# A change to a kernel

A Trainium2 kernel in Tile for eight cores. Each change is traced through the code before it is run; then its result is given, and at the end why.

## The inputs

From the reference program:

~~~python
D_MODEL = 1024
BATCH = 1
SEQ = 1024
DEPTH = 1
CTX_LEN = 256
GRID_W = 64
FOURIER_GROUPS = 4
FOURIER_GROUP_DIM = 128
FOURIER_WIDTH = FOURIER_GROUPS * FOURIER_GROUP_DIM
MLA_HEADS = 8
QK_NOPE_DIM = 64
QK_ROPE_DIM = 32
V_HEAD_DIM = 64
Q_LORA_RANK = 256
KV_LORA_RANK = 128
MIX_WIDTH = FOURIER_WIDTH + MLA_HEADS * V_HEAD_DIM
KV_COL = FOURIER_WIDTH + Q_LORA_RANK
IN_WIDTH = FOURIER_WIDTH + Q_LORA_RANK + KV_LORA_RANK + QK_ROPE_DIM
D_FF = -(-8 * D_MODEL // (3 * 256)) * 256
ROPE_BASE = 10000.0
NORM_EPS = 1e-6
Q_BLOCK = 128
kernel_name = "hybrid_fnet_mla_dit_block"
_drawn_inputs = setup_float32
def setup_float32(seed: int = 0) -> dict:
    key = jax.random.key(0)
    ks = jax.random.split(key, 20)
    f32 = jnp.float32
    def w(k, shape, fan_in):
        return jax.random.normal(k, shape, f32) * fan_in ** -0.5
    def gain(k, shape):
        return 1.0 + 0.1 * jax.random.normal(k, shape, f32)
    return {
        "x": jax.random.normal(ks[0], (BATCH, SEQ, D_MODEL), f32),
        "c": jax.random.normal(ks[1], (BATCH, D_MODEL), f32),
        "ctx": jax.random.normal(ks[2], (BATCH, CTX_LEN, D_MODEL), f32),
        "c_ctx": jax.random.normal(ks[3], (D_MODEL,), f32),
        "w_ada": w(ks[4], (DEPTH, D_MODEL, 6 * D_MODEL), D_MODEL),
        "b_ada": 0.02 * jax.random.normal(ks[5], (DEPTH, 6 * D_MODEL), f32),
        "g_pre_mix": gain(ks[6], (DEPTH, D_MODEL)),
        "g_post_mix": gain(ks[7], (DEPTH, D_MODEL)),
        "g_pre_ffn": gain(ks[8], (DEPTH, D_MODEL)),
        "g_post_ffn": gain(ks[9], (DEPTH, D_MODEL)),
        "w_in": w(ks[10], (DEPTH, D_MODEL, IN_WIDTH), D_MODEL),
        "g_q_a": gain(ks[11], (DEPTH, Q_LORA_RANK)),
        "w_q_b": w(ks[12], (DEPTH, Q_LORA_RANK, MLA_HEADS * (QK_NOPE_DIM + QK_ROPE_DIM)), Q_LORA_RANK),
        "g_kv_a": gain(ks[13], (DEPTH, KV_LORA_RANK)),
        "w_kv_b": w(ks[14], (DEPTH, KV_LORA_RANK, MLA_HEADS * (QK_NOPE_DIM + V_HEAD_DIM)), KV_LORA_RANK),
        "w_fourier": w(ks[15], (DEPTH, FOURIER_GROUPS, FOURIER_GROUP_DIM, FOURIER_GROUP_DIM), FOURIER_GROUP_DIM),
        "w_out": w(ks[16], (DEPTH, MIX_WIDTH, D_MODEL), MIX_WIDTH),
        "w_gate": w(ks[17], (DEPTH, D_MODEL, D_FF), D_MODEL),
        "w_up": w(ks[18], (DEPTH, D_MODEL, D_FF), D_MODEL),
        "w_down": w(ks[19], (DEPTH, D_FF, D_MODEL), D_FF),
    }
def setup_float32(seed=0):
    import zlib
    import numpy as np
    out = dict(_drawn_inputs(seed))
    spreads = {}
    factors = {'ctx': 4.186, 'g_q_a': 8.0}
    for name, (base, spread) in spreads.items():
        noise = np.random.default_rng([zlib.crc32(name.encode()), seed]).standard_normal(out[name].shape)
        drawn = base * np.exp(spread * noise) if base else spread * noise
        out[name] = __import__('jax').numpy.asarray(drawn.astype(out[name].dtype))
    for name, factor in factors.items():
        out[name] = (out[name] * factor).astype(out[name].dtype)
    return out
def setup_inputs():
    return {k: jnp.asarray(v).astype(jnp.bfloat16) for k, v in setup_float32(0).items()}
~~~

## The kernel

This version passes the check below. Lines that stand in the diff are not repeated here, as marked.

~~~python
import math
from contextlib import ExitStack
import numpy as np
import ml_dtypes
import concourse.bass as bass
from concourse import mybir
from concourse.libnrt import PhysicalAddress, get_dma_mask_from_physical, logical_to_physical_core_id
BF = mybir.dt.bfloat16
F32 = mybir.dt.float32
ACT = mybir.ActivationFunctionType
ALU = mybir.AluOpType
AX = mybir.AxisListType
ALL = ("core_a", "core_b", "hbm")
RG = [list(range(8))]
EPS = 1e-6
T, D, F = 1024, 1024, 2816
KT = 8
NF = F // 256
# ... lines 19 to 24 stand in the diff
        "w_up": (None, None, "hbm"),
        "w_down": (None, "hbm", None),
    }
def _tables():
    bf = ml_dtypes.bfloat16
    t = np.arange(T)
    ang = 2 * np.pi * ((t[:, None] * t[None, :]) % T) / T
    cs = np.cos(ang) / math.sqrt(T)
    sn = np.sin(ang) / math.sqrt(T)
    dft = np.zeros((8, 128, 8, 256), np.float32)
    for r in range(8):
        for k in range(8):
            dft[r, :, k, 0:128] = cs[k * 128:(k + 1) * 128, r * 128:(r + 1) * 128]
            dft[r, :, k, 128:256] = sn[k * 128:(k + 1) * 128, r * 128:(r + 1) * 128]
    c = np.arange(128)
    ac = 2 * np.pi * ((c[:, None] * c[None, :]) % 128) / 128
    cdft = np.concatenate([np.cos(ac), -np.sin(ac)], axis=1) / math.sqrt(128)
    half = 8
    inv = 10000.0 ** (-np.arange(half, dtype=np.float64) / half)
    row, col = t // 64, t % 64
    ar, acol = row[:, None] * inv[None], col[:, None] * inv[None]
# ... lines 46 to 57 stand in the diff
    ph = _phys(arm, r)
    pa = PhysicalAddress.from_phys(ph)
    return dict(pid=pa.pnc, routing_id=pa.rid, dma_engine_mask=get_dma_mask_from_physical(arm.pa.phys, ph))
def _engines(arm, src, dst):
    return bin(get_dma_mask_from_physical(_phys(arm, src), _phys(arm, dst))).count("1")
def kernel(tc, ins, outs):
    nc = tc.nc
# ... lines 65 to 75 stand in the diff
    def sb(shape, dt, name, **k):
        return sp.tile(shape, dt, name=name, **k)
    def psA(name, dt=F32):
        return ps.tile([128, 1024], dt, name=name, tag="A", bufs=2)
    def psB(name, dt=F32):
# ... lines 81 to 149 stand in the diff
        replica_groups=RG,
        shared_outs=[modall[:], kvT[:], K[64:96, :], Q[0:96, :], U[:], m8[:], attn[:], h2P[:], yrecv[:], o_all[:]],
        sems=12))
    (s_mod, s_kv, s_q, s_u, s_m8, s_at, s_h2, s_y, s_o0, s_o1, s_o2, s_o3) = cc.sems
# ... lines 154 to 192 stand in the diff
    for h in range(2):
        pxt = psB("pxt", BF)
# ... lines 195 to 207 stand in the diff
    S.copy(flat(cT[:]), pct[:, 0:256])
# ... lines 209 to 244 stand in the diff
    cosb, sinb = rope[:, 0:32], rope[:, 32:64]
    t1 = sb([128, 32], F32, "t1")
    t2 = sb([128, 2, 2, 8], F32, "t2")
    kr4 = pkv[:, 128:160].rearrange("p (a h e) -> p a h e", a=2, h=2)
    sn4 = sinb.rearrange("p (a h e) -> p a h e", a=2, h=2)
    V.tensor_tensor(t1[:], pkv[:, 128:160], cosb, ALU.mult)
# ... lines 251 to 282 stand in the diff
        P.matmul(pqr[:, 0:256], lhsT=qaT[:, k, :], rhs=wq3[:, k, :, 64:96], start=(k == 0), stop=(k == 1))
    pqn = psB("pqn")
    for k in range(2):
        P.matmul(pqn[:], lhsT=qaT[:, k, :], rhs=wq3[:, k, :, 0:64], start=(k == 0), stop=(k == 1))
    qs = sb([128, 8, 96], BF, "qs")
    rq = st[:, 9:10]
    S.activation(qs[:, :, 0:64], pqn[:].rearrange("p (h c) -> p h c", c=64), ACT.Copy, scale=rq)
    qt1 = sb([128, 8, 32], F32, "qt1")
    qt2 = sb([128, 8, 2, 2, 8], F32, "qt2")
    csr = sb([128, 64], F32, "csr")
    V.tensor_scalar(csr[:], rope[:], rq, None, ALU.mult)
    pr3 = pqr[:, 0:256].rearrange("p (h c) -> p h c", c=32)
    V.tensor_tensor(qt1[:], pr3, csr[:, 0:32].unsqueeze(1).to_broadcast([128, 8, 32]), ALU.mult)
    sn5 = csr[:, 32:64].rearrange("p (a b e) -> p a b e", a=2, b=2)
    q5 = pr3.rearrange("p h (a b e) -> p h a b e", a=2, b=2)
    for b in range(2):
        V.tensor_tensor(qt2[:, :, :, b, :], q5[:, :, :, 1 - b, :],
                        sn5[:, :, b, :].unsqueeze(1).to_broadcast([128, 8, 2, 8]), ALU.mult)
# ... lines 301 to 307 stand in the diff
        for h in range(4):
            P.transpose(pqt[0:96, h * 128:(h + 1) * 128], qs[:, 4 * h2 + h, :], ident)
# ... lines 310 to 319 stand in the diff
    wo = ins["w_out"][0].rearrange("(k p) c -> p k c", p=128)
    wg = ins["w_gate"][0].rearrange("(k p) c -> p k c", p=128)
    wu = ins["w_up"][0].rearrange("(k p) c -> p k c", p=128)
    wd = ins["w_down"][0].rearrange("(k p) c -> p k c", p=128)
    def load_gu(i):
        f, n = GCH[i]
        SY.dma_start(out=gate[i][:], in_=wg[:, :, f * 128:(f + n) * 128])
        SY.dma_start(out=up[i][:], in_=wu[:, :, f * 128:(f + n) * 128])
# ... lines 328 to 337 stand in the diff
    kflat = flat(kvT[:])
    pka, pkb, pkc2 = psB("pka"), psB("pkb"), psB("pkc2")
    for pk_, o, n, eng in ((pka, 0, 512, V.tensor_copy), (pkb, 512, 512, S.copy), (pkc2, 1024, 256, V.tensor_copy)):
        P.matmul(pk_[0:64, 0:n], lhsT=wkv[:, 0:64], rhs=kflat[:, o:o + n], start=True, stop=True)
        eng(K[0:64, o:o + n], pk_[0:64, 0:n])
    pv = psA("pv")
    for j in range(10):
        P.matmul(pv[:, j * 64:(j + 1) * 64], lhsT=kflat[:, j * 128:(j + 1) * 128], rhs=wkv[:, 64:128],
                 start=(j == 0 or j == 8), stop=True, skip_group_check=True)
    S.copy(Vt[:, :, 0:64], pv[:, 0:640].rearrange("p (j c) -> p j c", c=64))
    mdft = sb([128, 4, 256], BF, "mdft")
    fA = sb([128, 4, 256], BF, "fA")
    mixT = sb([128, KT, 128], BF, "mixT")
    def f_weights(g2):
        pmc = psB("pmc")
        for gg in range(2):
            for q in range(2):
                P.matmul(pmc[:, gg * 256 + q * 128:gg * 256 + (q + 1) * 128], lhsT=cdft[:, q * 128:(q + 1) * 128],
                         rhs=wf[:, g2 * 2 + gg, :], start=True, stop=True)
        V.tensor_copy(flat(mdft[:, g2 * 2:g2 * 2 + 2, :]), pmc[:])
    def f_time(g):
        pf = psB("pf")
        for r in range(8):
            P.matmul(pf[:, 0:256], lhsT=U[:, r, g * 128:(g + 1) * 128], rhs=dft[:, r, :], start=(r == 0), stop=(r == 7))
        V.tensor_copy(fA[:, g, :], pf[:, 0:256])
    def f_chan():
        pf2 = psB("pf2")
        for g in range(4):
            for q in range(2):
                P.matmul(pf2[:, g * 128:(g + 1) * 128], lhsT=mdft[:, g, q * 128:(q + 1) * 128],
                         rhs=fA[:, g, q * 128:(q + 1) * 128], start=(q == 0), stop=(q == 1))
        S.copy(flat(mixT[:, 0:4, :]), pf2[:])
    cc.wait_inc(s_q, i_q, acquire=[Q[0:96, :]])
    sc = (64 + 32) ** -0.5
    mx1 = sb([128, 8], F32, "mx1")
    mx2 = sb([128, 8], F32, "mx2")
    mxb = sb([128, 8], BF, "mxb")
    rec = sb([128, 8], F32, "rec")
    mine_at = sb([128, 8, 64], BF, "mine_at")
    V.memset(mx2[:], -3.0e38)
    pr2s = {}
    reds = {}
    def s_tile(t):
        qq = Q[0:96, t * 128:(t + 1) * 128]
        pa = psA("pa")
        for o in (0, 512):
            P.matmul(pa[:, o:o + 512], lhsT=qq, rhs=K[0:96, o:o + 512], start=True, stop=True)
        pr2 = psB("pr2")
        P.matmul(pr2[:, 0:256], lhsT=qq, rhs=K[0:96, 1024:1280], start=True, stop=True)
        reds[t] = (pa, pr2)
    def s_max(t, assist):
        pa, pr2 = reds[t]
        if assist:
            sc_ = sb([128, 1280], BF, "scopy", bufs=2)
            S.copy(sc_[:, 0:1024], pa[:])
            S.copy(sc_[:, 1024:1280], pr2[:, 0:256])
            V.tensor_scalar(sc_[:], sc_[:], 1.0, -3.0e38, ALU.mult, ALU.max, accum_out=mx1[:, t:t + 1])
        else:
            V.tensor_reduce(mx1[:, t:t + 1], pa[:], AX.X, ALU.max)
            V.tensor_reduce(mx2[:, t:t + 1], pr2[:, 0:256], AX.X, ALU.max)
    def max_row(g):
        V.tensor_tensor(mxb[:, 4 * g:4 * g + 4], mx1[:, 4 * g:4 * g + 4], mx2[:, 4 * g:4 * g + 4], ALU.max)
        pmr = psB("pmr")
        for i in range(4):
            t = 4 * g + i
            P.matmul(pmr[96:128, i * 128:(i + 1) * 128], lhsT=mxb[:, t:t + 1].to_broadcast([128, 32]), rhs=nident,
                     start=True, stop=True, tile_position=(0, 96))
        S.copy(Q[96:97, g * 512:(g + 1) * 512], pmr[96:97, :])
    pos, pes = {}, {}
    def st_tile(g, j):
        pst = psB("pst")
        P.matmul(pst[:], lhsT=K[0:97, j * 128:(j + 1) * 128], rhs=Q[0:97, g * 512:(g + 1) * 512], start=True, stop=True)
        pe = sb([128, 512], BF, "pexp", bufs=6)
        S.activation(pe[:], pst[:], ACT.Exp, scale=sc)
        pes[(g, j)] = pe
    def pv_tile(g, j):
        if j == 0:
            pos[g] = psB("po")
        po, pe = pos[g], pes[(g, j)]
        for i in range(4):
            P.matmul(po[:, i * 65:(i + 1) * 65], lhsT=pe[:, i * 128:(i + 1) * 128],
                     rhs=Vt[:, j, :], start=(j == 0 and i == 0), stop=(j == 9), skip_group_check=True)
    def finish(g):
        po3 = pos[g][:, 0:260].rearrange("p (h c) -> p h c", c=65)
        V.reciprocal(rec[:, 4 * g:4 * g + 4], po3[:, :, 64])
        V.tensor_tensor(mine_at[:, 4 * g:4 * g + 4, :], po3[:, :, 0:64],
                        rec[:, 4 * g:4 * g + 4].unsqueeze(2).to_broadcast([128, 4, 64]), ALU.mult)
    def run(g, seq):
        for it in seq.split():
            i = int(it[1:])
            if it[0] == "j":
                st_tile(g, i)
            elif it[0] == "p":
                pv_tile(g, i)
            else:
                s_tile(i)
                s_max(i, False)
    for t in range(4):
# ... lines 436 to 457 stand in the diff
    f_weights(0)
    run(1, "j3 p1 j4 p2")
    f_weights(1)
    run(1, "j5 p3 j6 p4")
    f_time(1)
    run(1, "j7 p5 j8 p6 j9 p7 p8 p9")
    finish(1)
    i_at = cc.remote_dma_broadcast_einops(attn[:], mine_at[:], remote_sem=s_at, rearrange="R p S c -> S p R c")
    S.copy(gate[1][0:1, 0, 0:1], mine_at[0:1, 7, 0:1])
    load_gu(1)
# ... lines 468 to 478 stand in the diff
    f_time(3)
    f_chan()
    pys = [psA("py0"), psA("py1")]
    def wo_mm(n, ks):
        for k in ks:
            P.matmul(pys[n][:, 0:512], lhsT=mixT[:, k, :], rhs=wout[k // 4][:, k % 4, n * 512:(n + 1) * 512],
                     start=(k == 0), stop=(k == KT - 1))
    for n in range(2):
        wo_mm(n, range(4))
    cc.wait_inc(s_at, i_at, acquire=[attn[:]])
    for h in range(2):
        pat = psB("pat", BF)
        for i in range(2):
            P.transpose(pat[:, i * 128:(i + 1) * 128], flat(attn[:, 4 * h + 2 * i:4 * h + 2 * i + 2, :]), ident)
        (V.tensor_copy, S.copy)[h](flat(mixT[:, 4 + 2 * h:6 + 2 * h, :]), pat[:, 0:256])
    for n in range(2):
        wo_mm(n, range(4, 8))
    x1 = sb([128, D], F32, "x1")
    yg = sb([128, D], F32, "yg", tag="tmp")
    jk = sb([128, 512], F32, "jk", tag="jq")
    HS = [slice(n * 512, (n + 1) * 512) for n in range(2)]
    def two_rstd(slot, a, b):
        G.tensor_scalar(a, a, EPS, None, ALU.add)
        G.tensor_scalar(slot, b, a, None, ALU.add)
        G.tensor_tensor(slot, slot, mhalf[:], ALU.pow)
    for n in range(2):
# ... lines 505 to 517 stand in the diff
        S.activation(jk[:], x1[:, HS[n]], ACT.Square, scale=D ** -0.5, accum_out=st[:, 14 + n:15 + n])
    two_rstd(st[:, 16:17], st[:, 14:15], st[:, 15:16])
    g_rows(Gf, 2)
    warm(4)
    xh2 = sb([128, D], BF, "xh2", tag="xh")
    V.tensor_scalar(xh2[:, HS[0]], x1[:, HS[0]], st[:, 16:17], None, ALU.mult)
    S.activation(xh2[:, HS[1]], x1[:, HS[1]], ACT.Copy, scale=st[:, 16:17])
    h2T = sb([128, KT, 128], BF, "h2T", tag="hT")
    for h in range(2):
        px2 = psB("px2", BF)
        for kk in range(4):
            k = 4 * h + kk
            P.transpose(px2[:, kk * 128:(kk + 1) * 128], xh2[:, k * 128:(k + 1) * 128], ident)
# ... lines 531 to 541 stand in the diff
    down = [sb([128, n, D], BF, f"down{f}", tag=tg) for (f, n), tg in zip(DCH, ("w8a", "w8b", "w6"))]
    V.tensor_copy(down[0][0:1, 0, 0:1], h2T[0:1, 3, 0:1])
    for i, (f, n) in enumerate(DCH):
        SY.dma_start(out=down[i][:], in_=wd[:, f:f + n, :])
    hm = sb([128, 2, NF, 128], BF, "hm")
    def gu(t, f0, n):
        src = (h2T, h2P)[t]
        pg_, pu_ = psB("pg_"), psB("pu_")
        for dst, w in ((pg_, gate), (pu_, up)):
            for i in range(n):
                f = f0 + i
                for k in range(KT):
                    P.matmul(dst[:, i * 128:(i + 1) * 128], lhsT=w[f // 4][:, k, (f % 4) * 128:(f % 4 + 1) * 128],
                             rhs=src[:, k, :], start=(k == 0), stop=(k == KT - 1))
        sg = sb([128, 512], F32, "sg", bufs=2)
        S.activation(sg[:, 0:n * 128], pg_[:, 0:n * 128], ACT.Silu)
        V.tensor_tensor(flat(hm[:, t, f0:f0 + n, :]), sg[:, 0:n * 128], pu_[:, 0:n * 128], ALU.mult)
    gu(0, 0, 4)
    gu(1, 0, 4)
    gu(1, 4, 4)
    gu(1, 8, 3)
    gu(0, 4, 4)
    def dn(t, py_, n):
        for f in range(NF):
            P.matmul(py_[:, 0:512], lhsT=hm[:, t, f, :], rhs=down[f // 4][:, f % 4, HS[n]],
                     start=(f == 0), stop=(f == NF - 1 and t == 1))
    ysend = sb([128, D], BF, "ysend", tag="xT")
    for n in range(2):
        pyp = psA("pyp")
        dn(1, pyp, n)
        (V.tensor_copy, S.copy)[n](ysend[:, HS[n]], pyp[:, 0:512])
    gu(0, 8, 3)
    for arm in tc.SwitchCoreId([ET.Pool], n=128):
        cc.remote_dma(yrecv[:], ysend[:], remote_sem=s_y, **_route(arm, (arm.logical % 8) ^ 1))
    cc.wait_inc(s_y, 16, acquire=[yrecv[:]])
    yg2 = sb([128, D], F32, "yg2", tag="tmp")
    for n in range(2):
        py2 = psA("py2")
        dn(0, py2, n)
        P.matmul(py2[:, 0:512], lhsT=ident, rhs=yrecv[:, HS[n]], start=False, stop=True)
        S.activation(jk[:], py2[:, 0:512], ACT.Square, scale=D ** -0.5, accum_out=st[:, 18 + n:19 + n])
        V.tensor_tensor(yg2[:, HS[n]], py2[:, 0:512], Gf[:, HS[n]], ALU.mult)
    two_rstd(st[:, 20:21], st[:, 18:19], st[:, 19:20])
    o_sb = [sb([128, 512], BF, f"o_sb{n}") for n in range(2)]
    osems = ((s_o0, s_o1), (s_o2, s_o3))
    for n in range(2):
        V.scalar_tensor_tensor(o_sb[n][:], yg2[:, HS[n]], st[:, 20:21], x1[:, HS[n]], ALU.mult, ALU.add)
    o3 = out[0].rearrange("(r p) f -> p r f", p=128)
    for n in range(2):
        hs = HS[n]
        for arm in tc.SwitchCoreId([ET.Pool, ET.SP], n=128):
            me = arm.logical % 8
            if me:
                cc.remote_dma(o_all[:, me - 1, hs], o_sb[n][:], remote_sem=osems[n][me // 4], **_route(arm, 0))
            else:
                SY.dma_start(out=out[0, 0:128, hs], in_=o_sb[n][:])
                cc.wait_inc(osems[n][0], sum(_engines(arm, r, 0) for r in range(1, 4)), acquire=[o_all[:, 0:3, hs]])
                SY.dma_start(out=o3[:, 1:4, hs], in_=o_all[:, 0:3, hs])
                cc.wait_inc(osems[n][1], sum(_engines(arm, r, 0) for r in range(4, 8)), acquire=[o_all[:, 3:7, hs]])
                SY.dma_start(out=o3[:, 4:8, hs], in_=o_all[:, 3:7, hs])
    cc_stack.close()
    stack.close()
~~~

## The check

Each version is built for the chip and then run in the instruction-level simulator with its race detector on. The run must end, and the outputs must be finite and agree with the reference within bounds. A version can fail by a data race, a semaphore race, a deadlock, NaN or inf, wrong values, a read of memory that it has not written, or a refusal by the build. The simulator fills memory that was never written with NaN and refuses most reads of bytes that still belong to an earlier tile. Tile gives a tile its slot at its first write; tiles of one tag take their slots in the order in which the code first writes them, while other ready work may be reordered; a deadlock over slots is found when the kernel is built.

## Change 1, to the kernel above

~~~diff
--- before.py
+++ after.py
@@ -19,6 +19,9 @@
 def input_shard_spec():
     return {
         "x": (None, ALL, None),
+        "c": (None, ALL),
+        "c_ctx": (ALL,),
+        "w_ada": (None, ALL, None),
         "ctx": (None, ALL, None),
         "w_kv_b": (None, None, ALL),
         "w_gate": (None, None, "hbm"),
@@ -46,12 +49,9 @@
     cos32 = np.concatenate([np.cos(ar), np.cos(ar), np.cos(acol), np.cos(acol)], 1)
     sin32 = np.concatenate([-np.sin(ar), np.sin(ar), -np.sin(acol), np.sin(acol)], 1)
     rope = np.concatenate([cos32, sin32], 1).reshape(8, 128, 64).astype(np.float32)
-    sel = np.zeros((8, 4, 128), np.float32)
-    for i, r in enumerate((0, 1, 6, 7)):
-        sel[r, i, :] = 1.0
     ident = np.eye(128, dtype=np.float32)
     consts = np.concatenate([ident, -ident, cdft], axis=1)
-    return (dft.reshape(8, 128, 2048).astype(bf), consts.astype(bf), rope, sel.reshape(8, 512).astype(bf))
+    return (dft.reshape(8, 128, 2048).astype(bf), consts.astype(bf), rope)
 def _phys(arm, r):
     return logical_to_physical_core_id(arm.logical - arm.logical % 8 + r, arm.node_id_4, trn_type="TRN2")
 def _route(arm, r):
@@ -65,11 +65,10 @@
     out = outs[0]
     V, S, G, P, SY = nc.vector, nc.scalar, nc.gpsimd, nc.tensor, nc.sync
     ET = mybir.EngineType
-    dft_np, const_np, rope_np, sel_np = _tables()
+    dft_np, const_np, rope_np = _tables()
     dft_d = nc.inline_tensor(dft_np, name="dft_tab")
     const_d = nc.inline_tensor(const_np, name="const_tab")
     rope_d = nc.inline_tensor(rope_np, name="rope_tab")
-    sel_d = nc.inline_tensor(sel_np, name="sel_tab")
     stack = ExitStack()
     sp = stack.enter_context(tc.sbuf_pool(name="sb", bufs=1))
     ps = stack.enter_context(tc.psum_pool(name="ps", bufs=1))
@@ -81,69 +80,73 @@
         return ps.tile([128, 512 if dt == F32 else 1024], dt, name=name, tag="B", bufs=4)
     def flat(ap):
         return ap.rearrange("p a b -> p (a b)")
-    rowsA = sb([16, 128], BF, "rowsA")
-    rowsB = sb([96, 128], BF, "rowsB")
+    cin = sb([128, 2], BF, "cin")
+    rowsB = sb([83, 128], BF, "rowsB")
     consts = sb([128, 512], BF, "consts")
     ident, nident, cdft = consts[:, 0:128], consts[:, 128:256], consts[:, 256:512]
     x_sb = sb([128, D], BF, "x_sb")
     ctx_sb = sb([32, D], BF, "ctx_sb")
-    a1 = sb([128, KT, 256], BF, "a1", tag="tmp")
-    a2 = sb([128, KT, 512], BF, "a2", tag="w8a")
-    w_kv = sb([128, KT, 160], BF, "w_kv")
-    w_q = sb([128, KT, 256], BF, "w_q")
-    w_u = sb([128, KT, 512], BF, "w_u", tag="w8b")
+    a1 = sb([128, 2048], BF, "a1", tag="tmp")
+    a2 = sb([128, 4096], BF, "a2", tag="w8a")
+    w_qkv = [sb([128, 4, 416], BF, f"w_qkv{i}") for i in range(2)]
+    w_u = [sb([128, 4, 512], BF, f"w_u{i}", tag=tg) for i, tg in enumerate(("wu0", "wu1"))]
     wq = sb([128, 2, 768], BF, "wq")
     wkv = sb([128, 128], BF, "wkv")
     rope = sb([128, 64], F32, "rope")
     dft = sb([128, KT, 256], BF, "dft")
     wf = sb([128, 4, 128], BF, "wf")
-    sel = sb([8, 512], BF, "sel")
-    gb8 = sb([8, 512], BF, "gb8")
-    gp8 = sb([8, 512], BF, "gp8")
     wout = [sb([128, 4, D], BF, f"wout{i}") for i in range(2)]
     GCH = [(0, 4), (4, 4), (8, 3)]
     gate = [sb([128, KT, n * 128], BF, f"gate{f}") for f, n in GCH]
     up = [sb([128, KT, n * 128], BF, f"up{f}") for f, n in GCH]
     DCH = [(0, 4), (4, 4), (8, 3)]
-    modall = sb([128, 8, 4], F32, "modall")
+    modall = sb([128, 8, 32], F32, "modall")
     kvT = sb([128, 8, 160], BF, "kvT")
     K = sb([97, 1280], BF, "K")
     Q = sb([128, T], BF, "Q")
     U = sb([128, 8, 512], BF, "U")
-    m8 = sb([8, 512], F32, "m8")
+    m8 = sb([128, 8, 32], F32, "m8")
     attn = sb([128, 8, 64], BF, "attn")
     h2P = sb([128, KT, 128], BF, "h2P")
     yrecv = sb([128, D], BF, "yrecv")
     o_all = sb([128, 7, D], BF, "o_all")
     st = sb([128, 32], F32, "st")
-    cols = sb([128, 64], F32, "cols")
+    cols = sb([128, 83], F32, "cols")
     Vt = sb([128, 10, 65], BF, "Vt")
     mhalf = sb([128, 1], F32, "mhalf")
-    V.memset(rowsB[:], 0.0)
-    V.memset(mhalf[:], -0.5)
+    wz = sb([128, 512], BF, "wz")
+    ones = sb([128, 1], BF, "ones")
+    V.memset(wz[:], 0.0)
     V.memset(st[:], 1.0)
-    V.memset(K[96:97, :], 1.0)
-    V.memset(gp8[:], 1.0)
-    V.memset(Vt[:, :, 64:65], 1.0)
+    G.memset(mhalf[:], -0.5)
+    G.memset(ones[:], 1.0)
+    G.memset(Vt[:, :, 64:65], 1.0)
+    G.memset(K[96:97, :], 1.0)
     def act_rstd(slot, ss, parts=128):
         G.tensor_scalar(slot, ss, EPS, None, ALU.add)
         G.tensor_tensor(slot, slot, mhalf[0:parts, :], ALU.pow)
     stack.enter_context(tc.manual_schedule(engines=None))
     w_ada, b_ada = ins["w_ada"], ins["b_ada"]
     wi = ins["w_in"][0].rearrange("(k p) c -> p k c", p=128)
-    S.dma_start(out=rowsA[0:8, :], in_=ins["c"][0].rearrange("(k p) -> k p", p=128))
+    def rows(eng, r0, n, src):
+        eng.dma_start(out=rowsB[r0:r0 + n, :], in_=src.rearrange("(k p) -> k p", p=128))
     SY.dma_start(out=x_sb[:], in_=ins["x"][0])
+    S.dma_start(out=cin[:, 0:1], in_=ins["c"][0].rearrange("(p o) -> p o", o=1))
+    S.dma_start(out=cin[:, 1:2], in_=ins["c_ctx"].rearrange("(p o) -> p o", o=1))
+    SY.dma_start(out=a1[:], in_=w_ada[0, :, 0:2048])
+    S.dma_start(out=consts[:], in_=const_d[:, :])
+    rows(SY, 0, 48, b_ada[0])
+    rows(SY, 48, 8, ins["g_pre_mix"][0])
+    SY.dma_start(out=ctx_sb[:], in_=ins["ctx"][0])
+    th = sb([128, 2], F32, "th")
+    S.activation(th[:], st[:, 30:32], ACT.Exp)
+    rows(SY, 80, 1, ins["g_kv_a"][0])
+    rows(SY, 81, 2, ins["g_q_a"][0])
+    rows(S, 56, 8, ins["g_pre_ffn"][0])
+    rows(S, 64, 8, ins["g_post_mix"][0])
+    rows(S, 72, 8, ins["g_post_ffn"][0])
+    SY.dma_start(out=w_qkv[0][:], in_=wi[:, 0:4, 512:928])
     pid = SY.partition_id()
-    S.dma_start(out=rowsA[8:16, :], in_=ins["c_ctx"].rearrange("(k p) -> k p", p=128))
-    S.dma_start(out=consts[:], in_=const_d[:, :])
-    S.dma_start(out=rowsB[16:32, :], in_=b_ada[0, 0:2048].rearrange("(k p) -> k p", p=128))
-    S.dma_start(out=rowsB[0:8, :], in_=ins["g_pre_mix"][0].rearrange("(k p) -> k p", p=128))
-    SY.dma_start(out=a1[:], in_=w_ada[0, :, bass.ds(pid * 256, 256)].rearrange("(k p) c -> p k c", p=128))
-    SY.dma_start(out=ctx_sb[:], in_=ins["ctx"][0])
-    SY.dma_start(out=rowsB[32:33, :], in_=ins["g_kv_a"][:, :])
-    SY.dma_start(out=rowsB[33:35, :], in_=ins["g_q_a"][0].rearrange("(k p) -> k p", p=128))
-    SY.dma_start(out=rowsB[8:16, :], in_=ins["g_pre_ffn"][0].rearrange("(k p) -> k p", p=128))
-    SY.dma_start(out=w_kv[:], in_=wi[:, :, 768:928])
     SY.dma_start(out=rope[:], in_=rope_d[bass.ds(pid, 1), :, :].rearrange("o p c -> p (o c)"))
     cc_stack = ExitStack()
     cc = cc_stack.enter_context(tc.collective(
@@ -154,39 +157,44 @@
     def warm(n):
         pw = psB("pw")
         for _ in range(n):
-            P.matmul(pw[:], lhsT=ident, rhs=consts[:], start=True, stop=True)
+            P.matmul(pw[:], lhsT=wz[:, 0:128], rhs=wz[:], start=True, stop=True)
     xh = sb([128, D], BF, "xh", tag="xh")
     ch = sb([32, D], BF, "ch")
+    warm(6)
+    S.activation(th[:], cin[:], ACT.Exp, scale=-1.0)
+    V.tensor_scalar(th[:], th[:], 1.0, None, ALU.add)
+    hc = sb([128, 2], F32, "hc")
+    V.reciprocal(hc[:], th[:])
+    sil = sb([128, 2], BF, "sil")
+    V.tensor_tensor(sil[:], hc[:], cin[:], ALU.mult)
     V.tensor_tensor_reduce(out=xh[:], in0=x_sb[:], in1=x_sb[:], scale=1.0 / D, scalar=EPS, op0=ALU.mult, op1=ALU.add,
                            accum_out=st[:, 0:1])
     G.tensor_tensor(st[:, 1:2], st[:, 0:1], mhalf[:], ALU.pow)
-    prA = psB("prA", BF)
-    P.transpose(prA[:, 0:16], rowsA[:], ident[0:16, 0:16])
-    th = sb([128, 16], F32, "th")
-    S.activation(th[:], prA[:, 0:16], ACT.Exp, scale=-1.0)
-    V.tensor_scalar(th[:], th[:], 1.0, None, ALU.add)
-    hc = sb([128, 16], F32, "hc")
-    V.reciprocal(hc[:], th[:])
-    sil = sb([128, 2, 8], BF, "sil")
-    V.tensor_tensor(flat(sil[:]), hc[:], prA[:, 0:16], ALU.mult)
-    warm(4)
+    prB = psB("prB", BF)
+    P.transpose(prB[:, 0:83], rowsB[:], ident[0:83, 0:83])
+    V.tensor_copy(cols[:], prB[:, 0:83])
+    g_pre, g_pf, g_pm, g_po = (cols[:, 48 + 8 * i:56 + 8 * i] for i in range(4))
+    g_kv, g_q = cols[:, 80:81], cols[:, 81:83]
+    b8 = sb([128, 48], F32, "b8")
+    G.tensor_scalar(b8[:], cols[:, 0:48], 0.125, None, ALU.mult)
+    for o in (8, 32):
+        G.tensor_scalar(b8[:, o:o + 8], b8[:, o:o + 8], 0.125, None, ALU.add)
+    warm(2)
     pm1 = psB("pm1")
-    for j in range(2):
-        for k in range(KT):
-            P.matmul(pm1[:, j * 2:j * 2 + 2], lhsT=a1[:, k, j * 128:(j + 1) * 128], rhs=sil[:, :, k],
-                     start=(k == 0), stop=(k == KT - 1))
-    mod1 = sb([128, 4], F32, "mod1")
-    V.tensor_copy(mod1[:], pm1[:, 0:4])
+    for j in range(16):
+        P.matmul(pm1[:, j * 2:j * 2 + 2], lhsT=a1[:, j * 128:(j + 1) * 128], rhs=sil[:], start=True, stop=True)
+    mod1 = sb([128, 32], F32, "mod1")
+    V.tensor_tensor(mod1[:].rearrange("p (j c) -> p j c", c=2), pm1[:, 0:32].rearrange("p (j c) -> p j c", c=2),
+                    b8[:, 0:16].unsqueeze(2).to_broadcast([128, 16, 2]), ALU.add)
     i_mod = cc.remote_dma_broadcast_einops(modall[:], mod1[:], remote_sem=s_mod, repeat="R p c -> S p R c")
-    V.tensor_copy(w_q[0:1, 0, 0:1], mod1[0:1, 0:1])
-    SY.dma_start(out=w_q[:], in_=wi[:, :, 512:768])
+    V.tensor_copy(w_qkv[1][0:1, 0, 0:1], mod1[0:1, 0:1])
+    SY.dma_start(out=w_qkv[1][:], in_=wi[:, 4:8, 512:928])
+    SY.dma_start(out=wq[:], in_=ins["w_q_b"][0].rearrange("(k p) c -> p k c", p=128))
     SY.dma_start(out=wkv[:], in_=ins["w_kv_b"][0])
-    SY.dma_start(out=wq[:], in_=ins["w_q_b"][0].rearrange("(k p) c -> p k c", p=128))
-    SY.dma_start(out=w_u[:], in_=wi[:, :, 0:512])
+    SY.dma_start(out=w_u[0][:], in_=wi[:, 0:4, 0:512])
     junk2 = psA("junk2")
     S.activation(junk2[0:32, :], ctx_sb[:], ACT.Square, scale=D ** -0.5, accum_out=st[0:32, 2:3])
     act_rstd(st[0:32, 3:4], st[0:32, 2:3], 32)
-    warm(2)
     V.tensor_scalar(xh[:], x_sb[:], st[:, 1:2], None, ALU.mult)
     xT = sb([128, KT, 128], BF, "xT", tag="xT")
     cT = sb([128, KT, 32], BF, "cT")
@@ -195,13 +203,8 @@
         for k in range(4):
             P.transpose(pxt[:, k * 128:(k + 1) * 128], xh[:, (4 * h + k) * 128:(4 * h + k + 1) * 128], ident)
         (V.tensor_copy, S.copy)[h](flat(xT[:, 4 * h:4 * h + 4, :]), pxt[:, 0:512])
-    prB = psB("prB", BF)
-    P.transpose(prB[:, 0:96], rowsB[:], ident[0:96, 0:96])
-    V.tensor_copy(cols[:], prB[:, 0:64])
-    g_pre, g_pf, b_m = cols[:, 0:8], cols[:, 8:16], cols[:, 16:32]
-    g_kv, g_q = cols[:, 32:33], cols[:, 33:35]
-    V.tensor_scalar(cols[:, 24:32], cols[:, 24:32], 1.0, None, ALU.add)
     V.tensor_scalar(ch[:], ctx_sb[:], st[0:32, 3:4], None, ALU.mult)
+    warm(2)
     pct = psB("pct", BF)
     for k in range(KT):
         P.transpose(pct[:, k * 32:(k + 1) * 32], ch[:, k * 128:(k + 1) * 128], ident[0:32, 0:32])
@@ -209,36 +212,35 @@
     warm(3)
     cc.wait_inc(s_mod, i_mod, acquire=[modall[:]])
     mods = sb([128, 16, 2], F32, "mods")
-    V.tensor_tensor(mods[:], modall[:].rearrange("p r (j c) -> p (r j) c", c=2),
-                    b_m.unsqueeze(2).to_broadcast([128, 16, 2]), ALU.add)
+    V.tensor_reduce(flat(mods[:]), modall[:].rearrange("p r c -> p c r"), AX.X, ALU.add)
     Ac = sb([128, 8, 2], F32, "Ac")
     V.tensor_tensor(Ac[:], mods[:, 8:16, :], g_pre.unsqueeze(2).to_broadcast([128, 8, 2]), ALU.mult)
     hT = sb([128, KT, 128], BF, "hT", tag="hT")
     hcT = sb([128, KT, 32], BF, "hcT")
+    hcf = sb([128, KT, 32], F32, "hcf")
+    G.tensor_tensor(hcf[:], cT[:], Ac[:, :, 1:2].to_broadcast([128, 8, 32]), ALU.mult)
+    G.tensor_tensor(hcT[:], hcf[:], mods[:, 0:8, 1:2].to_broadcast([128, 8, 32]), ALU.add)
     for k in range(KT):
-        if k % 4 == 3:
+        if k in (2, 5, 7):
             S.activation(hT[:, k, :], xT[:, k, :], ACT.Identity, bias=mods[:, k, 0:1], scale=Ac[:, k, 0:1])
         else:
             V.tensor_scalar(hT[:, k, :], xT[:, k, :], Ac[:, k, 0:1], mods[:, k, 0:1], ALU.mult, ALU.add)
-    for k in range(KT):
-        if k < 2:
-            V.tensor_scalar(hcT[:, k, :], cT[:, k, :], Ac[:, k, 1:2], mods[:, k, 1:2], ALU.mult, ALU.add)
-        elif k < 4:
-            S.activation(hcT[:, k, :], cT[:, k, :], ACT.Identity, bias=mods[:, k, 1:2], scale=Ac[:, k, 1:2])
-        else:
-            G.tensor_scalar(hcT[:, k, :], cT[:, k, :], Ac[:, k, 1:2], mods[:, k, 1:2], ALU.mult, ALU.add)
     pkv = psB("pkv")
     for k in range(KT):
-        P.matmul(pkv[:, 0:160], lhsT=hT[:, k, :], rhs=w_kv[:, k, :], start=(k == 0), stop=(k == KT - 1))
+        P.matmul(pkv[:, 0:160], lhsT=hT[:, k, :], rhs=w_qkv[k // 4][:, k % 4, 256:416], start=(k == 0), stop=(k == KT - 1))
+    pqa = []
+    for c in range(2):
+        pqa.append(psB("pqa"))
+        for k in range(KT):
+            P.matmul(pqa[c][:, 0:128], lhsT=w_qkv[k // 4][:, k % 4, c * 128:(c + 1) * 128], rhs=hT[:, k, :],
+                     start=(k == 0), stop=(k == KT - 1))
     pkc = psB("pkc")
     for k in range(KT):
-        P.matmul(pkc[0:32, 0:160], lhsT=hcT[:, k, :], rhs=w_kv[:, k, :], start=(k == 0), stop=(k == KT - 1))
-    pqa = psB("pqa")
-    for k in range(KT):
-        P.matmul(pqa[:, 0:256], lhsT=hT[:, k, :], rhs=w_q[:, k, :], start=(k == 0), stop=(k == KT - 1))
+        P.matmul(pkc[0:32, 0:160], lhsT=hcT[:, k, :], rhs=w_qkv[k // 4][:, k % 4, 256:416], start=(k == 0), stop=(k == KT - 1))
     kvn = sb([128, 160], BF, "kvn")
     kvc = sb([32, 160], BF, "kvc")
-    qa = sb([128, 256], BF, "qa")
+    qaT = sb([128, 2, 128], BF, "qaT")
+    sqq = sb([128, 2, 128], BF, "sqq")
     jq = sb([128, 512], F32, "jq", tag="jq")
     S.activation(jq[:, 0:128], pkv[:, 0:128], ACT.Square, scale=128 ** -0.5, accum_out=st[:, 4:5])
     act_rstd(st[:, 5:6], st[:, 4:5])
@@ -251,32 +253,34 @@
     V.tensor_tensor(t2[:, :, 0, :], kr4[:, :, 1, :], sn4[:, :, 0, :], ALU.mult)
     V.tensor_tensor(t2[:, :, 1, :], kr4[:, :, 0, :], sn4[:, :, 1, :], ALU.mult)
     V.tensor_tensor(kvn[:, 128:160], t1[:], t2[:].rearrange("p a h e -> p (a h e)"), ALU.add)
+    V.tensor_scalar(kvn[:, 0:128], pkv[:, 0:128], st[:, 5:6], None, ALU.mult)
+    for c in range(2):
+        V.tensor_scalar(qaT[:, c, :], pqa[c][:, 0:128], g_q[:, c:c + 1], None, ALU.mult)
     S.activation(jq[0:32, 128:256], pkc[0:32, 0:128], ACT.Square, scale=128 ** -0.5, accum_out=st[0:32, 6:7])
     act_rstd(st[0:32, 7:8], st[0:32, 6:7], 32)
+    for c in range(2):
+        S.activation(sqq[:, c, :], pqa[c][:, 0:128], ACT.Square)
     V.tensor_copy(kvc[:, 128:160], pkc[0:32, 128:160])
-    V.tensor_scalar(kvn[:, 0:128], pkv[:, 0:128], st[:, 5:6], None, ALU.mult)
     V.tensor_scalar(kvc[:, 0:128], pkc[0:32, 0:128], st[0:32, 7:8], None, ALU.mult)
-    S.copy(qa[:], pqa[:, 0:256])
-    S.activation(jq[:, 256:512], pqa[:, 0:256], ACT.Square, scale=256 ** -0.5, accum_out=st[:, 8:9])
-    act_rstd(st[:, 9:10], st[:, 8:9])
     mine_kv = sb([128, 160], BF, "mine_kv")
     mine_kr = sb([96, 160], BF, "mine_kr")
     pt = psB("pt", BF)
     P.transpose(pt[64:96, 256:384], kvn[:, 128:160], ident)
+    P.transpose(pt[:, 0:128], kvn[:, 0:128], ident)
+    pss = psA("pss")
+    for c in range(2):
+        P.matmul(pss[:, 0:1], lhsT=sqq[:, c, :], rhs=ones[:], start=(c == 0), stop=(c == 1))
     P.transpose(pt[64:96, 384:416], kvc[:, 128:160], ident[0:32, 0:32])
-    P.transpose(pt[:, 0:128], kvn[:, 0:128], ident)
     P.transpose(pt[:, 128:160], kvc[:, 0:128], ident[0:32, 0:32])
+    V.tensor_scalar(st[:, 8:9], pss[:, 0:1], 1.0 / 256, EPS, ALU.mult, ALU.add)
     V.tensor_scalar(mine_kv[:], pt[:, 0:160], g_kv, None, ALU.mult)
     V.tensor_copy(mine_kr[64:96, :], pt[64:96, 256:416])
+    G.tensor_tensor(st[:, 9:10], st[:, 8:9], mhalf[:], ALU.pow)
     i_kv = cc.remote_dma_broadcast_einops(kvT[:], mine_kv[:], remote_sem=s_kv, repeat="R p c -> S p R c")
     i_kv += cc.remote_dma_broadcast_einops(K[64:96, :].rearrange("p (r c) -> p r c", r=8), mine_kr[64:96, :],
                                            remote_sem=s_kv, repeat="R p c -> S p R c")
-    pq = psB("pq", BF)
-    for k in range(2):
-        P.transpose(pq[:, k * 128:(k + 1) * 128], qa[:, k * 128:(k + 1) * 128], ident)
-    qaT = sb([128, 2, 128], BF, "qaT")
-    for k in range(2):
-        S.activation(qaT[:, k, :], pq[:, k * 128:(k + 1) * 128], ACT.Copy, scale=g_q[:, k:k + 1])
+    V.tensor_copy(w_u[1][0:1, 0, 0:1], mine_kv[0:1, 0:1])
+    SY.dma_start(out=w_u[1][:], in_=wi[:, 4:8, 0:512])
     wq3 = wq[:].rearrange("p k (h c) -> p k h c", c=96)
     pqr = psB("pqr")
     for k in range(2):
@@ -301,7 +305,7 @@
     V.tensor_tensor(qs[:, :, 64:96], qt1[:], qt2[:].rearrange("p h a b e -> p h (a b e)"), ALU.add)
     pu = psA("pu")[:, 0:512]
     for k in range(4):
-        P.matmul(pu[:], lhsT=hT[:, k, :], rhs=w_u[:, k, :], start=(k == 0), stop=(k == KT - 1))
+        P.matmul(pu[:], lhsT=hT[:, k, :], rhs=w_u[k // 4][:, k % 4, :], start=(k == 0), stop=(k == KT - 1))
     mine_q = sb([96, 8, 128], BF, "mine_q")
     for h2 in range(2):
         pqt = psB("pqt", BF)
@@ -310,10 +314,10 @@
         (V.tensor_copy, S.copy)[h2](flat(mine_q[:, 4 * h2:4 * h2 + 4, :]), pqt[0:96, 0:512])
     i_q = cc.remote_dma_broadcast_einops(Q[0:96, :].rearrange("p (r c) -> p r c", r=8), mine_q[:],
                                          remote_sem=s_q, rearrange="R p S c -> S p R c")
-    V.tensor_copy(a2[0:1, 0, 0:1], mine_q[0:1, 0, 0:1])
-    SY.dma_start(out=a2[:], in_=w_ada[0, :, bass.ds(pid * 512 + 2048, 512)].rearrange("(k p) c -> p k c", p=128))
+    V.tensor_copy(a2[0:1, 0:1], mine_q[0:1, 0, 0:1])
+    SY.dma_start(out=a2[:], in_=w_ada[0, :, 2048:6144])
     for k in range(4, KT):
-        P.matmul(pu[:], lhsT=hT[:, k, :], rhs=w_u[:, k, :], start=(k == 0), stop=(k == KT - 1))
+        P.matmul(pu[:], lhsT=hT[:, k, :], rhs=w_u[k // 4][:, k % 4, :], start=(k == 0), stop=(k == KT - 1))
     mine_u = sb([128, 512], BF, "mine_u")
     S.copy(mine_u[:], pu[:])
     i_u = cc.remote_dma_broadcast_einops(U[:], mine_u[:], remote_sem=s_u, repeat="R p c -> S p R c")
@@ -328,10 +332,6 @@
     S.copy(dft[0:1, 0, 0:1], mine_u[0:1, 0:1])
     SY.dma_start(out=dft[:], in_=dft_d[bass.ds(pid, 1), :, :].rearrange("o p (k c) -> p (o k) c", c=256))
     SY.dma_start(out=wf[:], in_=ins["w_fourier"][0].rearrange("g c d -> c g d"))
-    SY.dma_start(out=sel[:], in_=sel_d[:, :])
-    SY.dma_start(out=gb8[:], in_=b_ada[0, 2048:6144].rearrange("(r c) -> r c", c=512))
-    SY.dma_start(out=gp8[0:2, :], in_=ins["g_post_mix"][0].rearrange("(r c) -> r c", c=512))
-    SY.dma_start(out=gp8[6:8, :], in_=ins["g_post_ffn"][0].rearrange("(r c) -> r c", c=512))
     for i in range(2):
         SY.dma_start(out=wout[i][:], in_=wo[:, i * 4:i * 4 + 4, :])
     cc.wait_inc(s_kv, i_kv, acquire=[kvT[:], K[64:96, :]])
@@ -436,22 +436,27 @@
         s_tile(t)
         s_max(t, t % 2 == 1)
     s_tile(4)
+    max_row(0)
     pm2 = psB("pm2")
-    for k in range(KT):
-        P.matmul(pm2[0:1, :], lhsT=sil[:, 0, k:k + 1], rhs=a2[:, k, :], start=(k == 0), stop=(k == KT - 1))
-    max_row(0)
-    mod2 = sb([128, 512], F32, "mod2", tag="jq")
-    V.tensor_copy(mod2[0:1, :], pm2[0:1, :])
-    i_m8 = cc.remote_dma_broadcast_einops(m8[:], mod2[0:1, :], remote_sem=s_m8, repeat="R p c -> S (R p) c")
+    for j in range(32):
+        P.matmul(pm2[:, j:j + 1], lhsT=a2[:, j * 128:(j + 1) * 128], rhs=sil[:, 0:1], start=True, stop=True)
+    mod2 = sb([128, 32], F32, "mod2")
+    V.tensor_tensor(mod2[:], pm2[:, 0:32], b8[:, 16:48], ALU.add)
+    i_m8 = cc.remote_dma_broadcast_einops(m8[:], mod2[:], remote_sem=s_m8, repeat="R p c -> S p R c")
     s_max(4, False)
     run(0, "t5 j0 j1 j2 p0 t6 j3 p1 j4 p2 j5 p3 t7 j6 p4 j7 p5 j8 p6 j9 p7 p8 p9")
     max_row(1)
     finish(0)
     load_gu(0)
     cc.wait_inc(s_m8, i_m8, acquire=[m8[:]])
-    G.tensor_tensor(m8[:], m8[:], gb8[:], ALU.add)
-    m8g = sb([8, 512], BF, "m8g")
-    G.tensor_tensor(m8g[:], m8[:], gp8[:], ALU.mult)
+    mods2 = sb([128, 32], F32, "mods2")
+    V.tensor_reduce(mods2[:], m8[:].rearrange("p r c -> p c r"), AX.X, ALU.add)
+    gcol = sb([128, 16], BF, "gcol")
+    G.tensor_tensor(gcol[:, 0:8], mods2[:, 0:8], g_pm, ALU.mult)
+    G.tensor_tensor(gcol[:, 8:16], mods2[:, 24:32], g_po, ALU.mult)
+    Bf = mods2[:, 8:16]
+    Af = sb([128, 8], F32, "Af")
+    G.tensor_tensor(Af[:], mods2[:, 16:24], g_pf, ALU.mult)
     cc.wait_inc(s_u, i_u, acquire=[U[:]])
     f_time(0)
     run(1, "j0 j1 j2 p0")
@@ -468,11 +473,13 @@
     load_gu(2)
     Gm = sb([128, D], BF, "Gm")
     Gf = sb([128, D], BF, "Gf")
-    ABf = sb([128, 16], F32, "ABf")
     def g_rows(dst, i):
         for n in range(2):
             pg = psB("pg")
-            P.matmul(pg[:], lhsT=sel[:, (i + n) * 128:(i + n + 1) * 128], rhs=m8g[:], start=True, stop=True)
+            for b in range(4):
+                j = i * 4 + n * 4 + b
+                P.matmul(pg[:, b * 128:(b + 1) * 128], lhsT=gcol[:, j:j + 1].to_broadcast([128, 128]), rhs=ident,
+                         start=True, stop=True)
             (V.tensor_copy, S.copy)[n](dst[:, n * 512:(n + 1) * 512], pg[:])
     f_time(2)
     g_rows(Gm, 0)
@@ -505,13 +512,6 @@
         S.activation(jk[:], pys[n][:, 0:512], ACT.Square, scale=D ** -0.5, accum_out=st[:, 10 + n:11 + n])
         V.tensor_tensor(yg[:, HS[n]], pys[n][:, 0:512], Gm[:, HS[n]], ALU.mult)
     two_rstd(st[:, 12:13], st[:, 10:11], st[:, 11:12])
-    pc8 = psB("pc8", BF)
-    for b in range(4):
-        P.transpose(pc8[:, b * 8:(b + 1) * 8], m8g[:, b * 128:(b + 1) * 128], ident[0:8, 0:8])
-    for q in range(2):
-        src = pc8[:, 0:32].rearrange("p (b r) -> p r b", r=8)[:, 2 + 2 * q:4 + 2 * q, :]
-        V.tensor_scalar(ABf[:, q * 8:(q + 1) * 8].rearrange("p (r b) -> p r b", b=4), src, float(q), None, ALU.add)
-    V.tensor_tensor(ABf[:, 8:16], ABf[:, 8:16], g_pf, ALU.mult)
     warm(6)
     for n in range(2):
         V.scalar_tensor_tensor(x1[:, HS[n]], yg[:, HS[n]], st[:, 12:13], x_sb[:, HS[n]], ALU.mult, ALU.add)
@@ -531,11 +531,11 @@
         for kk in range(4):
             k = 4 * h + kk
             if h == 0:
-                V.tensor_scalar(h2T[:, k, :], px2[:, kk * 128:(kk + 1) * 128], ABf[:, 8 + k:9 + k], ABf[:, k:k + 1],
+                V.tensor_scalar(h2T[:, k, :], px2[:, kk * 128:(kk + 1) * 128], Af[:, k:k + 1], Bf[:, k:k + 1],
                                 ALU.mult, ALU.add)
             else:
-                S.activation(h2T[:, k, :], px2[:, kk * 128:(kk + 1) * 128], ACT.Identity, bias=ABf[:, k:k + 1],
-                             scale=ABf[:, 8 + k:9 + k])
+                S.activation(h2T[:, k, :], px2[:, kk * 128:(kk + 1) * 128], ACT.Identity, bias=Bf[:, k:k + 1],
+                             scale=Af[:, k:k + 1])
     for arm in tc.SwitchCoreId([ET.Pool], n=128):
         cc.remote_dma(h2P[:], h2T[:], remote_sem=s_h2, **_route(arm, (arm.logical % 8) ^ 1))
     cc.wait_inc(s_h2, 16, acquire=[h2P[:]])
~~~

### Trace

1. The diff, hunk by hunk.
- Shard spec: `c`, `c_ctx` and `w_ada` become row shards.
- `_tables` and setup: `sel` goes.
- Tiles: `rowsA`, `sel`, `gb8`, `gp8` leave. `cin`, `wz`, `ones` arrive. `w_kv`/`w_q` become `w_qkv`. `w_u` becomes two tiles under `wu0`, `wu1`. `modall`, `m8` and `cols` change shape.
- Loads: `rows(...)` fills `rowsB`; `cin` takes two columns.
- Modulation: partial products per core, bias/8, summed after each broadcast.
- Context modulation: moves to G through `hcf`.
- Query path: `pqa` computed transposed, sum of squares through `pss` (tag A).
- Late: `mod2`, `mods2`, `gcol`, `Af`, `Bf` replace `m8g` and `ABf`; `g_rows` rewritten.

2. Are the partial sums complete? Each core holds 128 rows, so `ins["c"][0]` has 128 elements and `w_ada[0, :, 0:2048]` is [128, 2048]. For j = 0, 7, 15 `pm1[:, j*2:j*2+2]` receives chunk j against `sil` [128, 2]. `V.tensor_reduce(flat(mods[:]), modall[:].rearrange("p r c -> p c r"), AX.X, ALU.add)` adds the eight parts. The bias is `cols[:, 0:48]` times 0.125, eight times; columns 8..15 and 32..39 add 0.125, giving the 1 + scale terms. The values agree.

3. Is all of `rowsB` written before its transpose? Starts 0, 48, 56, 64, 72, 80, 81 with counts 48, 8, 8, 8, 8, 1, 2 cover rows 0..82 exactly. The transpose has 83 bf16 columns, an odd count. The Trainium skill's PSUM page says an odd count zeroes the half-word after the last element; `V.tensor_copy(cols[:], prB[:, 0:83])` stops before it. Harmless.

4. Do the gain columns match their names? `48 + 8*i` gives pre-mix 48, pre-FFN 56, post-mix 64, post-FFN 72, the order of the `rows` calls. In `mods2`, columns 0:8 are the mix gate, 8:16 the shift, 16:24 one plus scale, 24:32 the FFN gate; `gcol`, `Bf` and `Af` use them so. In `g_rows`, i = 0 takes j = 0..7 and i = 2 takes j = 8..15. A broadcast stationary column against `ident` yields `gcol[n, j]` on every output row. The four blocks in a bank each start, but their columns are disjoint and none accumulates further.

5. Is the transposed query path right? `lhsT=w_qkv[k // 4][:, k % 4, c*128:(c+1)*128]` with `rhs=hT[:, k, :]` gives [latent, token]. k = 0, 3 use tile 0; k = 4, 7 use tile 1. `g_q[:, c:c+1]` is a per-partition scalar, as needed. `sqq` against `ones` [128, 1] gives a per-token sum; 1/256 plus EPS, then `pow`, leaves the rstd in `st[:, 9:10]`. The gain enters `qaT` only and not the norm, as it should.

6. Can the PSUM slots stall? Tag B runs `pkv`, `pqa`, `pqa`, `pkc`, four slots. `pt` takes the slot of `pkv`, whose last reader is the write of `kvn[:, 0:128]` on V, placed before `pt`. `pqr` takes a `pqa` slot after the `qaT` and `sqq` reads. `pss` takes a tag A slot and is read by V before `pu` matters. No cycle appears.

7. Operand legality: G touches only SBUF in `hcf`, `hcT`, `b8`, `gcol`, `Af` and the memsets. V reads one PSUM tensor in `mod1` and `mod2`. `th` is first filled from `st[:, 30:32]`, which the memset set to 1.0. `wz` is zeroed before `warm(6)`. These hold.

8. Space is next, since `w_u` left tag `w8b`. `down` still uses `("w8a", "w8b", "w6")`, so `w8b` keeps its 8192 bytes for `down[1]`, while `wu0` and `wu1` add 4096 each. No other printed tile carries those two tags.

9. The old total, bytes per partition:
- rows, consts, x, ctx: 5632; `tmp` 4096; `w8a` 8192; `w_kv`, `w_q` 6656; `w8b` 8192; `wq`, `wkv`, `rope` 3584; `dft` 4096; `wf` 1024; sel group 3072; `wout` 16384. Subtotal 60928.
- `gate`, `up` 45056: 105984.
- `modall` to `o_all` (128, 2560, 2560, 2048, 8192, 2048, 1024, 2048, 2048, 14336) 36992: 142976.
- `st`, `cols`, `Vt`, `mhalf` 1688: 144664.
- `xh`, `ch` 4096, small tiles 176, `xT`, `cT` 2560, `mods`, `Ac` 192, `hT`, `hcT` 2560: 154248.
- `kvn` to `csr` 8448: 162696. `mine_q`, `mine_u` 3072; `mdft`, `fA`, `mixT` 6144; softmax columns 112; `mine_at` 1024: 173048.
- `scopy` 5120, `pexp` 6144, `m8g` 1024, `Gm`, `Gf` 4096, `ABf` 64, `x1` 4096: 193592.
- `w6` 6144, `hm` 5632, `sg` 4096, `o_sb` 2048: 211512.

10. The limit: the Trainium skill's SBUF page gives 224 KiB per partition less 16 KiB descriptor scratch, about 208 KiB or 212992 bytes. The old kernel fits with 1480 to spare, before any padding.

11. The change: `wu0`, `wu1` +8192; `modall` +896; `wz` +1024; `hcf` +1024; `b8` +192; `mod2` +128 (it left tag `jq`); `mods2` +128; `mod1` +112; `cols` +76; `gcol`, `Af` +64; `cin`, `ones` +6. Against these: sel group −3072, `m8` −1024, `m8g` −1024, `rowsA` −256, `th`, `hc`, `sil` −140, `ABf` −64; `qa` and `sqq` cancel. Net +6262, so 217774 bytes.

12. Does any sharing recover the 4782 bytes over? The pool is `bufs=1` by default, slots belong to tags, and every tile without a tag has its own name, except the repeated `scopy`, `pexp` and `sg`, already counted with their own `bufs`. `w_qkv`, `gate` and `up` are untagged. The printed lines show no overlap, so the pool does not fit.

13. Weighing: the arithmetic, layout, PSUM order and operand rules all held. The fault is the SBUF total, met at build time on every schedule. The uncertainty is the exact usable size, which the skill gives as approximate. The forecast is a refusal by the build for lack of space.

Verdict before the run: the build refuses it (chance of passing: 25 in 100).

### Result

The version was refused by the build.

~~~text
ValueError: Not enough space for pool "sb" with 212.875 kb per partition, max_allocated=0 in MemoryType.SB. There was 207.8740234375 kb per partition left
Pool allocated at kernel.py:89
~~~

## Trying a fix

Step 13 named this fault: its 217774 bytes are, with padding, the message's 212.875 kb for pool "sb", against 207.874 kb left. Step 11's `wu0` and `wu1` caused most. At least 5.001 kb must go; `x1` and `hm`, first written after the last `w_u` matmul, can reuse both slots.

~~~diff
--- before.py
+++ after.py
@@ -501,5 +501,5 @@
     for n in range(2):
         wo_mm(n, range(4, 8))
-    x1 = sb([128, D], F32, "x1")
+    x1 = sb([128, D], F32, "x1", tag="wu0")
     yg = sb([128, D], F32, "yg", tag="tmp")
     jk = sb([128, 512], F32, "jk", tag="jq")
@@ -544,5 +544,5 @@
     for i, (f, n) in enumerate(DCH):
         SY.dma_start(out=down[i][:], in_=wd[:, f:f + n, :])
-    hm = sb([128, 2, NF, 128], BF, "hm")
+    hm = sb([128, 2, NF, 128], BF, "hm", tag="wu1")
     def gu(t, f0, n):
         src = (h2T, h2P)[t]
~~~

`x1` fits `wu0` exactly, and `hm` enlarges `wu1` from 4096 to 5632 bytes, so the two save 8192 bytes: 204.875 kb, about 3 kb under the limit. Both wait only for the `pu` matmuls, which stand far earlier, so no slot cycle should arise. The refusal came before any simulation, so a fault in the new modulation or query path, such as the 83-column transpose, could still appear. Chance of passing: 81 in 100.

The patched version passed the check.

The pass confirms that the shortage was the only fault the check objects to, and that the pool now fits; no message prints its new size, so 204.875 kb remains a count. The patched version was not run on a chip. The patch cures the fault for the check and keeps the whole change. It gives up only separate slots for `x1` and `hm`, which now wait for the last `w_u` reads. `Gm` under `wu1`, instead of `hm`, would also fit by count.

## Why change 1 failed

Within one SBUF pool, and without `offset=`, tiles share space only by tag, and a tag's slot is as large as its largest tile, each slot padded to 32 bytes per partition. That is Tile's rule. Before the change `w_u` and `down[1]` shared `w8b`. Moving `w_u` out did not shrink that slot, since `down[1]` needs its 8192 bytes, and the rest of the change gave back only 1930 bytes of data.

On a chip. The build refuses this version, so no program exists and nothing reaches a chip.

The trace in hindsight. The forecast was right, for the real cause. Steps 8 to 12 decided it, and the unpadded sums recount exactly: 211512, +6262, 217774. Two margins are wrong, because step 10 took the skill's approximate 212992 as the limit; the message's figure is 212863 bytes. Step 10, "fits with 1480 to spare, before any padding": 1351. Step 12, "the 4782 bytes over": 4911 without padding, 5121 with the 210 bytes of padding. Step 12 was right that the tags as written share nothing more; the patched version had to add sharing. The refusal settles the doubt about usable size. It settles nothing of steps 2 to 7; those places were run in the patched version, which passed the check.

To carry over. When a change moves a tile out of a shared tag, check who else still holds that tag: the old slot keeps the size of its largest remaining tile, and the new tags add theirs in full. In a pool this close to the limit, add up all slots, each padded to 32 bytes.
